# A change to a kernel

A Trainium2 kernel in Tile for eight cores. Each change is traced through the code before it is run; then its result is given, and at the end why.

## The inputs

From the reference program:

~~~python
D_MODEL = 1024
BATCH = 1
SEQ = 512
DEPTH = 1
CHUNK = 64
N_MIXERS = 2
N_GDN_LAYERS = (DEPTH + N_MIXERS - 1) // N_MIXERS
N_SB_LAYERS = DEPTH // N_MIXERS
GDN_HEAD_DIM = 128
GDN_QK_HEADS = D_MODEL // GDN_HEAD_DIM
GDN_V_HEADS = 2 * GDN_QK_HEADS
GDN_KEY_DIM = GDN_QK_HEADS * GDN_HEAD_DIM
GDN_VAL_DIM = GDN_V_HEADS * GDN_HEAD_DIM
GDN_CONV_DIM = 2 * GDN_KEY_DIM + GDN_VAL_DIM
GDN_IN_DIM = GDN_CONV_DIM + GDN_VAL_DIM + 2 * GDN_V_HEADS
CONV_WIDTH = 4
SB_HEAD_DIM = 64
SB_HEADS = D_MODEL // SB_HEAD_DIM
Q_BLOCK = 128
FFN_HIDDEN = -(-(8 * D_MODEL) // (3 * 256)) * 256
EPS = 1e-6
kernel_name = "hybrid_gdn_stickbreaking_trunk"
_drawn_inputs = setup_float32
def setup_float32(seed: int = 0) -> dict:
    key = jax.random.key(0)
    ks = jax.random.split(key, 20)
    nrm = jax.random.normal
    f32 = jnp.float32
    x = nrm(ks[0], (BATCH, SEQ, D_MODEL), f32)
    gdn_w_in = nrm(ks[1], (N_GDN_LAYERS, D_MODEL, GDN_IN_DIM), f32) * D_MODEL ** -0.5
    gdn_conv_w = nrm(ks[2], (N_GDN_LAYERS, GDN_CONV_DIM, CONV_WIDTH), f32) * CONV_WIDTH ** -0.5
    gdn_a_log = jnp.log(jax.random.uniform(ks[3], (N_GDN_LAYERS, GDN_V_HEADS), f32, 1.0, 16.0))
    dt = jnp.exp(jax.random.uniform(ks[4], (N_GDN_LAYERS, GDN_V_HEADS), f32,
                                    math.log(1e-3), math.log(1e-1)))
    gdn_dt_bias = dt + jnp.log(-jnp.expm1(-dt))
    gdn_norm_w = 1.0 + 0.02 * nrm(ks[5], (N_GDN_LAYERS, GDN_HEAD_DIM), f32)
    gdn_w_out = nrm(ks[6], (N_GDN_LAYERS, GDN_VAL_DIM, D_MODEL), f32) * GDN_VAL_DIM ** -0.5
    sb_w_qkv = nrm(ks[7], (N_SB_LAYERS, D_MODEL, 3 * D_MODEL), f32) * D_MODEL ** -0.5
    sb_w_o = nrm(ks[8], (N_SB_LAYERS, D_MODEL, D_MODEL), f32) * D_MODEL ** -0.5
    mix_norm_w = 1.0 + 0.02 * nrm(ks[9], (DEPTH, D_MODEL), f32)
    ffn_norm_w = 1.0 + 0.02 * nrm(ks[10], (DEPTH, D_MODEL), f32)
    ffn_w_gate = nrm(ks[11], (DEPTH, D_MODEL, FFN_HIDDEN), f32) * D_MODEL ** -0.5
    ffn_w_up = nrm(ks[12], (DEPTH, D_MODEL, FFN_HIDDEN), f32) * D_MODEL ** -0.5
    ffn_w_down = nrm(ks[13], (DEPTH, FFN_HIDDEN, D_MODEL), f32) * FFN_HIDDEN ** -0.5
    final_norm_w = 1.0 + 0.02 * nrm(ks[14], (D_MODEL,), f32)
    return {"x": x, "gdn_w_in": gdn_w_in, "gdn_conv_w": gdn_conv_w, "gdn_a_log": gdn_a_log,
            "gdn_dt_bias": gdn_dt_bias, "gdn_norm_w": gdn_norm_w, "gdn_w_out": gdn_w_out,
            "sb_w_qkv": sb_w_qkv, "sb_w_o": sb_w_o, "mix_norm_w": mix_norm_w,
            "ffn_norm_w": ffn_norm_w, "ffn_w_gate": ffn_w_gate, "ffn_w_up": ffn_w_up,
            "ffn_w_down": ffn_w_down, "final_norm_w": final_norm_w}
def setup_float32(seed=0):
    import zlib
    import numpy as np
    out = dict(_drawn_inputs(seed))
    spreads = {}
    factors = {'gdn_norm_w': 4.45, 'mix_norm_w': 2.993, 'ffn_norm_w': 4.415, 'final_norm_w': 2.871}
    for name, (base, spread) in spreads.items():
        noise = np.random.default_rng([zlib.crc32(name.encode()), seed]).standard_normal(out[name].shape)
        drawn = base * np.exp(spread * noise) if base else spread * noise
        out[name] = __import__('jax').numpy.asarray(drawn.astype(out[name].dtype))
    for name, factor in factors.items():
        out[name] = (out[name] * factor).astype(out[name].dtype)
    return out
def setup_inputs():
    return {k: jnp.asarray(v).astype(jnp.bfloat16) for k, v in setup_float32(0).items()}
~~~

## The kernel

This version passes the check below. Parts that the changes do not touch are left out, as marked.

~~~python
from concourse import mybir, masks
import concourse.bass as bass
from concourse.kernels.custom_comms import mesh
AF = mybir.ActivationFunctionType
ALU = mybir.AluOpType
BF = mybir.dt.bfloat16
F32 = mybir.dt.float32
G8 = [list(range(8))]
EPS = 1e-6
ALL = ("core_a", "core_b", "hbm")
def input_shard_spec():
    return {
        "ffn_w_gate": (None, None, ALL),
        "ffn_w_up": (None, None, ALL),
        "ffn_w_down": (None, ALL, None),
    }
def bc(ap, axis, n):
    a = ap.unsqueeze(axis)
    shp = list(a.shape)
    shp[axis] = n
    return a.broadcast_to(shp)
def kernel(tc, ins, outs):
    nc = tc.nc
    V, S, P, T = nc.vector, nc.scalar, nc.gpsimd, nc.tensor
    x = ins["x"][0]
    w_in = ins["gdn_w_in"][0].rearrange("(k p) n -> p k n", p=128)
    with tc.sbuf_pool(name="sb", bufs=1) as sb, tc.psum_pool(name="ps", bufs=8) as pp:
        def tl(shape, dt, name, tag=None):
            if tag:
                return sb.tile(shape, dt, name=name, tag=tag)
            return sb.tile(shape, dt, name=name)
        def bank(name, dt=F32, shape=None, tag="t"):
            return pp.tile(shape or [128, 512], dt, name=name, tag=tag, bufs={"t": 4, "f": 3, "s": 1}[tag])
        xt = [tl([128, 1024], BF, f"xt{n}", f"xt{n}") for n in range(4)]
        nrm = tl([17, 128], BF, "nrm")
        mxn = tl([8, 128], BF, "mxn")
        nc.sync.dma_start(xt[0][:], x[0:128, :])
        nc.sync.dma_start(mxn[:], ins["mix_norm_w"][0].rearrange("(k p) -> k p", p=128))
        for n in range(1, 4):
            nc.scalar.dma_start(xt[n][:], x[n * 128 : (n + 1) * 128, :])
        pid = nc.sync.partition_id()
        wk = tl([128, 8, 128], BF, "wk", "wk")
        wq = tl([128, 8, 128], BF, "wq", "wq")
        wv = tl([128, 8, 256], BF, "wv", "wv")
        wz = tl([128, 8, 256], BF, "wz", "wz")
        wba = tl([128, 8, 4], BF, "wba")
        cw = tl([128, 4, 4], BF, "cw")
        dt_b = tl([128, 2], BF, "dt_b")
        al_b = tl([128, 2], BF, "al_b")
        cv = ins["gdn_conv_w"][0]
        nc.sync.dma_start(wk[:], w_in[:, :, bass.ds(pid * 128 + 1024, 128)])
        nc.sync.dma_start(cw[:, 1, :], cv[bass.ds(pid * 128 + 1024, 128), :])
        nc.sync.dma_start(wba[:, :, 0:2], w_in[:, :, bass.ds(pid * 2 + 6144, 2)])
        nc.sync.dma_start(wba[:, :, 2:4], w_in[:, :, bass.ds(pid * 2 + 6160, 2)])
        nc.sync.dma_start(dt_b[:], ins["gdn_dt_bias"][0:1, bass.ds(pid * 2, 2)].partition_broadcast(128))
        nc.sync.dma_start(al_b[:], ins["gdn_a_log"][0:1, bass.ds(pid * 2, 2)].partition_broadcast(128))
        nc.sync.dma_start(wq[:], w_in[:, :, bass.ds(pid * 128, 128)])
        nc.sync.dma_start(cw[:, 0, :], cv[bass.ds(pid * 128, 128), :])
        nc.sync.dma_start(wv[:], w_in[:, :, bass.ds(pid * 256 + 2048, 256)])
        nc.sync.dma_start(cw[:, 2:4, :], cv[bass.ds(pid * 256 + 2048, 256), :].rearrange("(v p) j -> p v j", p=128))
        nc.sync.dma_start(wz[:], w_in[:, :, bass.ds(pid * 256 + 4096, 256)])
        nc.sync.dma_start(nrm[0:8, :], ins["ffn_norm_w"][0].rearrange("(k p) -> k p", p=128))
        nc.sync.dma_start(nrm[8:16, :], ins["final_norm_w"].rearrange("(k p) -> k p", p=128))
        nc.sync.dma_start(nrm[16:17, :], ins["gdn_norm_w"][0:1, :])
        xo = tl([64, 1024], BF, "xo")
        nc.sync.dma_start(xo[:], x[bass.ds(pid * 64, 64), :])
        wo = tl([128, 16, 1024], BF, "wo")
        for i in range(4):
# ... lines 69 to 72 left out
        nc.sync.dma_start(wg[:], ins["ffn_w_gate"][0].rearrange("(k p) n -> p k n", p=128))
        nc.sync.dma_start(wu[:], ins["ffn_w_up"][0].rearrange("(k p) n -> p k n", p=128))
        nc.sync.dma_start(wd[:, 0:2, :], ins["ffn_w_down"][0, 0:256, :].rearrange("(k p) n -> p k n", p=128))
        nc.sync.dma_start(wd[0:96, 2, :], ins["ffn_w_down"][0, 256:352, :])
        HS = [slice(0, 64), slice(64, 128)]
        E = mybir.EngineType
        v42 = lambda t: t.rearrange("p (n h) -> p n h", h=2)
        idb = tl([128, 128], BF, "idb")
        id32 = tl([128, 128], F32, "id32")
        mhalf = tl([128, 8], F32, "mhalf")
        U32 = tl([128, 128], F32, "U32")
        Ub = tl([128, 128], BF, "Ub")
        BD32 = tl([128, 128], F32, "BD32")
        Lb = tl([128, 128], BF, "Lb")
        half32 = tl([128, 2, 128], F32, "half32")
        mi = tl([128, 64], BF, "mi")
        ms = tl([128, 64], BF, "ms")
        U64 = tl([128, 64], BF, "U64")
        L64 = tl([128, 64], BF, "L64")
        ones = tl([128, 128], BF, "ones")
        warm = tl([128, 512], BF, "warm")
        nw = tl([128, 28], F32, "nw")
        hT = tl([128, 8, 512], BF, "hT", "big0")
        ssx = tl([128, 4], F32, "ssx")
        rx = tl([128, 4], F32, "rx")
        dg = tl([128, 4, 4, 128], BF, "dg")
        pj = tl([128, 4, 515], BF, "pj")
        rb = tl([128, 512], F32, "rb")
        psm = bank("psm", tag="s")
        pba = psm[:, 0:16].rearrange("p (n c) -> p n c", c=4)
        pst = psm[:, 32:64]
        def mkdg(eng, g):
            eng.tensor_tensor(dg[:, g], bc(idb[:], 1, 4), bc(cw[:, g, :], 2, 128), ALU.mult)
        def proj(gi, w, tag="f"):
            p = bank("pproj", tag=tag)
            for k in range(8):
                T.matmul(p[:], w[:, k, :], hT[:, k, :], start=(k == 0), stop=(k == 7))
            V.tensor_tensor(pj[:, gi, 3:515], p[:], rb[:], ALU.mult)
        def dummy(n):
            for _ in range(n):
                T.matmul(pwarm[:], warm[:, 0:128], warm[:], start=True, stop=True)
        b16 = tl([128, 128], BF, "b16")
        b32 = tl([128, 128], BF, "b32")
        def blockdiag(b, n):
            nb_ = 128 // n
            P.memset(b[:], 1.0)
            v = b[:].rearrange("p (a f) -> p a f", f=n)
            P.affine_select(out=v, in_=v, compare_op=ALU.is_ge, fill=0.0, base=0, pattern=[[-n, nb_], [0, n]], channel_multiplier=1)
            P.affine_select(out=v, in_=v, compare_op=ALU.is_ge, fill=0.0, base=n - 1, pattern=[[n, nb_], [0, n]], channel_multiplier=-1)
        with tc.manual_schedule(engines={E.PE, E.Activation, E.DVE, E.Pool}):
            S.preload_act_table_set("natural_log_exp_and_others")
            rxh = tl([128, 4], BF, "rxh")
            rxl = tl([128, 4], BF, "rxl")
            pwarm = bank("pwarm", tag="f")
            V.memset(warm[:], 0.0)
            V.memset(pj[:, :, 0:3], 0.0)
            masks.make_identity(nc, idb[:])
            P.memset(mhalf[:], -0.5)
            masks.make_identity(nc, id32[:])
            P.memset(U32[:], 1.0)
            P.affine_select(out=U32[:], in_=U32[:], compare_op=ALU.is_ge, fill=0.0, base=0, pattern=[[1, 128]], channel_multiplier=-1)
            P.memset(U32[0:64, 64:128], 0.0)
            P.tensor_copy(Ub[:], U32[:])
            P.memset(BD32[:], 0.0)
            P.memset(BD32[0:64, 0:64], 1.0)
            P.memset(BD32[64:128, 64:128], 1.0)
            P.memset(ones[:], 1.0)
            dummy(5)
            pnw = bank("pnw", BF, [128, 28], "f")
            T.transpose(pnw[:, 20:28], mxn[:], idb[0:8, 0:8])
            V.tensor_copy(nw[:, 20:28], pnw[:, 20:28])
            pt = {}
            for hf in range(2):
                for kk in range(2):
                    pt[hf, kk] = bank(f"pt{hf}{kk}", BF, [128, 4, 256])
            def xtr(n):
                for k in range(8):
                    T.transpose(pt[n // 2, k // 4][:, k % 4, (n % 2) * 128 : (n % 2) * 128 + 128], xt[n][:, k * 128 : (k + 1) * 128], idb[:])
            def xsq(n):
                junk = sb.tile([128, 1024], BF, name="junk", bufs=1)
                S.activation(junk[:], xt[n][:], AF.Square, scale=1.0 / 32, accum_out=ssx[:, n : n + 1])
            def xr(n):
                P.tensor_scalar(ssx[:, n : n + 1], ssx[:, n : n + 1], EPS, None, ALU.add)
                P.tensor_tensor(rx[:, n : n + 1], ssx[:, n : n + 1], mhalf[:, 0:1], ALU.pow)
            def xev(eng, hf, k):
                cs = slice(hf * 256, hf * 256 + 256)
                src = pt[hf, k // 4][:, k % 4, :]
                if eng is S:
                    S.activation(hT[:, k, cs], src, AF.Copy, scale=nw[:, 20 + k : 21 + k])
                else:
                    V.tensor_scalar(hT[:, k, cs], src, nw[:, 20 + k : 21 + k], None, ALU.mult)
            xtr(0)
            xtr(1)
            xsq(0)
            xr(0)
            P.tensor_tensor(Lb[:], BD32[:], U32[:], ALU.subtract)
            P.memset(mi[:], 0.0)
            P.memset(ms[:], 0.0)
            P.memset(half32[:], 0.0)
            P.memset(half32[0:64, 0, :], 1.0)
            P.memset(half32[64:128, 1, :], 1.0)
            for k in range(8):
                xev(V, 0, k)
            xsq(1)
            xr(1)
            for hs in HS:
                P.affine_select(out=mi[hs], in_=mi[hs], compare_op=ALU.is_ge, fill=-30000.0, base=0, pattern=[[1, 64]], channel_multiplier=-1)
            xtr(2)
            xtr(3)
            xsq(2)
            xr(2)
            dummy(2)
            for k in range(4):
                xev(V, 1, k)
            V.tensor_copy(rxh[:, 0:3], rx[:, 0:3])
            V.tensor_tensor(rxl[:, 0:3], rx[:, 0:3], rxh[:, 0:3], ALU.subtract)
            xsq(3)
            xr(3)
            for hs in HS:
                P.affine_select(out=ms[hs], in_=ms[hs], compare_op=ALU.is_gt, fill=-30000.0, base=0, pattern=[[-1, 64]], channel_multiplier=1)
            for hs in HS:
                P.tensor_copy(L64[hs], Lb[hs, hs])
                P.tensor_copy(U64[hs], Ub[hs, hs])
            for k in range(4, 8):
                xev(S, 1, k)
            V.tensor_copy(rxh[:, 3:4], rx[:, 3:4])
            V.tensor_tensor(rxl[:, 3:4], rx[:, 3:4], rxh[:, 3:4], ALU.subtract)
            mkdg(V, 1)
            pk_ = bank("pprojk", tag="f")
            prb = bank("prb", tag="f")
            def kproj(hf):
                cs = slice(hf * 256, hf * 256 + 256)
                for k in range(8):
                    T.matmul(pk_[:, cs], wk[:, k, :], hT[:, k, cs], start=(k == 0), stop=(k == 7))
            def baproj(hf):
                for n in (2 * hf, 2 * hf + 1):
                    for k in range(8):
                        T.matmul(pba[:, n, :], hT[:, k, n * 128 : (n + 1) * 128], wba[:, k, :], start=(k == 0), stop=(k == 7))
            def rbmm(ns):
                for n in ns:
                    T.matmul(prb[:, n * 128 : (n + 1) * 128], rxh[:, n : n + 1].broadcast_to([128, 128]), idb[:], start=True, stop=False)
                    T.matmul(prb[:, n * 128 : (n + 1) * 128], rxl[:, n : n + 1].broadcast_to([128, 128]), idb[:], start=False, stop=True)
            kproj(0)
            rbmm((0, 1, 2))
            baproj(0)
            kproj(1)
            baproj(1)
            rbmm((3,))
            u = tl([128, 2, 4, 2], F32, "u")
            V.tensor_tensor(u[:, 0], pba[:, :, 2:4], bc(rx[:], 2, 2), ALU.mult)
            V.scalar_tensor_tensor(u[:, 1], pba[:, :, 0:2], -1.0, bc(rx[:], 2, 2), ALU.mult, ALU.mult)
            V.tensor_tensor(u[:, 0], u[:, 0], bc(dt_b[:], 1, 4), ALU.add)
            uf = u[:].rearrange("p a n h -> p (a n h)")
            ua = tl([128, 16], F32, "ua")
# ... lines 227 to 234 left out
            S.activation(ua[:], ua[:], AF.Ln, bias=1.0)
            S.preload_act_table_set("exp_and_others")
            sp = tl([128, 16], F32, "sp")
            V.scalar_tensor_tensor(sp[:], uf, 0.0, ua[:], ALU.max, ALU.add)
            g = tl([128, 8], F32, "g")
            gb = tl([128, 8], BF, "gb")
            V.scalar_tensor_tensor(v42(gb[:]), v42(sp[:, 0:8]), -1.0, bc(eA[:], 1, 4), ALU.mult, ALU.mult)
            V.scalar_tensor_tensor(v42(g[:]), v42(sp[:, 0:8]), -1.0, bc(eA[:], 1, 4), ALU.mult, ALU.mult)
            gL = tl([128, 8, 64], BF, "gL")
            gU = tl([128, 8, 64], BF, "gU")
            st = tl([128, 7, 8], F32, "st")
            V.tensor_scalar(st[:, 5], sp[:, 8:16], -1.0, None, ALU.mult)
            V.tensor_tensor(gL[:], bc(L64[:], 1, 8), bc(gb[:], 2, 64), ALU.mult)
            blockdiag(b16, 16)
            blockdiag(b32, 32)
            P.tensor_tensor(gU[:], bc(U64[:], 1, 8), bc(gb[:], 2, 64), ALU.mult)
            pck = bank("pck")
            kth = tl([128, 512], F32, "kth")
            kT = tl([128, 512], BF, "kT")
            sqk = tl([128, 512], BF, "sqk")
            c0, c1 = slice(0, 256), slice(256, 512)
            bq = bank("pq")
            for k in range(4):
                T.matmul(bq[:], wq[:, k, :], hT[:, k, :], start=(k == 0), stop=False)
            for hf in range(2):
                cs = slice(hf * 256, hf * 256 + 256)
                for j in range(4):
                    T.matmul(pck[:, cs], dg[:, 1, j, :], pj[:, 1, hf * 256 + j : hf * 256 + j + 256], start=(j == 0), stop=(j == 3))
            pEs = bank("pEs", F32, [128, 8, 64])
            T.matmul(pEs[:], idb[:], bc(ms[:], 1, 8), start=True, stop=False)
            pEi = bank("pEi", F32, [128, 8, 64])
            T.matmul(pEi[:], idb[:], bc(mi[:], 1, 8), start=True, stop=False)
            for k in range(4, 6):
                T.matmul(bq[:], wq[:, k, :], hT[:, k, :], start=False, stop=False)
            T.matmul(pEs[:], Ub[:], gL[:], start=False, stop=True)
            for k in range(6, 8):
                T.matmul(bq[:], wq[:, k, :], hT[:, k, :], start=False, stop=(k == 7))
            ex = tl([128, 7, 8], F32, "ex")
            Es = tl([128, 8, 64], BF, "Es")
            Es2 = tl([128, 4, 2, 64], BF, "Es2")
            nb = tl([128, 8], F32, "nb")
            nbb = tl([128, 8], BF, "nbb")
            pKK = bank("pKK", F32, [128, 4, 64], "f")
            psk = psm[:, 96:100]
            rk2 = tl([128, 4], F32, "rk2")
            rk = tl([128, 4], F32, "rk")
            Ns = [tl([128, 4, 64], BF, f"N{i}") for i in range(2)]
            S.activation(nb[:], st[:, 5], AF.Exp)
            S.activation(kth[:, c0], pck[:, c0], AF.Tanh, scale=0.5)
            S.activation(kth[:, c1], pck[:, c1], AF.Tanh, scale=0.5)
            S.activation(Es[:], pEs[:], AF.Exp)
            V.tensor_scalar(nbb[:], nb[:], -1.0, None, ALU.mult)
            V.scalar_tensor_tensor(kT[:, c0], kth[:, c0], 1.0, pck[:, c0], ALU.add, ALU.mult)
            V.scalar_tensor_tensor(kT[:, c1], kth[:, c1], 1.0, pck[:, c1], ALU.add, ALU.mult)
            V.tensor_tensor(sqk[:, c0], kT[:, c0], kT[:, c0], ALU.mult)
            S.activation(sqk[:, c1], kT[:, c1], AF.Square)
            bv = [bank("pv0", tag="f"), None]
            def vproj(h, ks):
                for k in ks:
                    T.matmul(bv[h][:], wv[:, k, 128 * h : 128 * h + 128], hT[:, k, :], start=(k == 0), stop=(k == 7))
            for n in range(4):
                for c in range(2):
                    ks = kT[:, n * 128 + c * 64 : n * 128 + c * 64 + 64]
                    T.matmul(pKK[HS[c], n, :], ks, ks, start=True, stop=True)
            for n in range(4):
                T.matmul(psk[:, n : n + 1], sqk[:, n * 128 : (n + 1) * 128], ones[:, 0:1], start=True, stop=True)
            pkr = bank("pkr", BF, [128, 4, 128])
            for n in range(4):
                T.transpose(pkr[:, n, :], kT[:, n * 128 : (n + 1) * 128], idb[:])
            T.matmul(pst[:, 0:8], U32[:], g[:], start=True, stop=True)
            T.matmul(pst[:, 8:16], BD32[:], g[:], start=True, stop=True)
            T.matmul(pst[:, 16:24], half32[:, 0, :], g[:], start=True, stop=True)
            T.matmul(pst[:, 24:32], half32[:, 1, :], g[:], start=True, stop=True)
            T.matmul(pEi[:], Lb[:], gU[:], start=False, stop=True)
            vproj(0, range(0, 4))
            V.tensor_tensor(Es2[:, 0:2].rearrange("p n h j -> p (n h) j"), Es[:, 0:4], bc(nbb[:, 0:4], 2, 64), ALU.mult)
            V.tensor_scalar(rk2[:], psk[:], 4 * EPS, None, ALU.add)
            V.reciprocal(rk2[:], rk2[:])
            def mkN(i):
                for n in (2 * i, 2 * i + 1):
                    V.scalar_tensor_tensor(Ns[i][:, 2 * (n % 2) : 2 * (n % 2) + 2, :], bc(pKK[:, n, :], 1, 2), rk2[:, n : n + 1], Es2[:, n], ALU.mult, ALU.mult)
            mkN(0)
            V.tensor_tensor(Es2[:, 2:4].rearrange("p n h j -> p (n h) j"), Es[:, 4:8], bc(nbb[:, 4:8], 2, 64), ALU.mult)
            mkN(1)
            Ei = tl([128, 4, 2, 64], BF, "Ei")
            kr = tl([128, 4, 128], BF, "kr")
# ... lines 321 to 323 left out
            m64 = tl([128, 64], BF, "m64")
            exb = tl([128, 7, 8], BF, "exb")
            nbg = tl([128, 8], BF, "nbg")
            qraw = tl([128, 512], F32, "qraw")
            S.activation(qraw[:], bq[:], AF.Copy)
            S.activation(Ei[:].rearrange("p n h j -> p (n h) j"), pEi[:], AF.Exp)
            mplus = tl([128, 4], F32, "mplus")
            P.memset(mplus[:], 0.5)
            for hs in HS:
                P.tensor_copy(m16[hs], b16[hs, hs])
                P.tensor_copy(id64[hs], idb[hs, hs])
                P.tensor_tensor(m32[hs], b32[hs, hs], b16[hs, hs], ALU.subtract)
                P.tensor_tensor(m64[hs], ones[hs, hs], b32[hs, hs], ALU.subtract)
            mkdg(P, 0)
            def e_small():
                V.tensor_copy(st[:, 0:4, :].rearrange("p a b -> p (a b)"), pst[:, 0:32])
                V.tensor_tensor(st[:, 6], st[:, 0], st[:, 5], ALU.add)
                V.tensor_tensor(st[:, 4], st[:, 1], st[:, 0], ALU.subtract)
                S.activation(ex[:].rearrange("p a b -> p (a b)"), st[:].rearrange("p a b -> p (a b)"), AF.Exp)
                S.preload_act_table_set("silu_and_others")
                V.tensor_copy(exb[:].rearrange("p a b -> p (a b)"), ex[:].rearrange("p a b -> p (a b)"))
                V.scalar_tensor_tensor(v42(nbg[:]), v42(ex[:, 6]), -1.0, bc(rk2[:], 2, 2), ALU.mult, ALU.mult)
            def mm(out, lhsT, rhs, start=True, stop=True):
                for m in range(4):
                    for c in range(2):
                        T.matmul(out[HS[c], m, :], lhsT[HS[c], m, :], rhs[HS[c], m, :], start=start, stop=(start or m == 3))
            def pb(name, dt=F32):
                return bank(name, dt, [128, 4, 64])
            D = [dict(N=Ns[i]) for i in range(2)]
            kd = tl([128, 8, 128], BF, "kd")
            kbn = tl([128, 8, 128], BF, "kbn")
            def tstep(name, f, eng, add=None):
                def run():
                    ps_ = []
# ... lines 358 to 373 left out
            def first():
                ps_ = []
                for i in range(2):
# ... lines 377 to 384 left out
                    V.tensor_tensor(d["N16"][:], Ns[i][:], bc(m16[:], 1, 4), ALU.mult)
                    V.tensor_tensor(d["N16T"][:], pNT[:], bc(m16[:], 1, 4), ALU.mult)
                for i in range(2):
                    S.activation(D[i]["NT"][:], ps_[i][:], AF.Copy)
                for i in range(2):
                    d = D[i]
                    V.tensor_tensor(d["T1"][:], d["N16"][:], bc(id64[:], 1, 4), ALU.add)
                P.tensor_tensor(pj[:, 0, 3:515], qraw[:], rb[:], ALU.mult)
                for i in range(2):
                    P.tensor_tensor(D[i]["B32T"][:], D[i]["NT"][:], bc(m32[:], 1, 4), ALU.mult)
            def pool2():
                mkdg(P, 2)
                P.tensor_tensor(pj[:, 2, 3:515], vraw[0][:], rb[:], ALU.mult)
                mkdg(P, 3)
            def pool3():
                for i in range(2):
                    P.tensor_tensor(D[i]["B64T"][:], D[i]["NT"][:], bc(m64[:], 1, 4), ALU.mult)
                P.tensor_tensor(rk[:], rk2[:], mplus[:], ALU.pow)
                P.tensor_tensor(pj[:, 3, 3:515], vraw[1][:], rb[:], ALU.mult)
            def e_kd(m):
                S.activation(kd[:, m, :], kr[:, m // 2, :], AF.Copy, scale=ex[:, 4, m : m + 1])
            W1 = tl([128, 8, 128], BF, "W1")
            W2 = tl([128, 8, 64], BF, "W2")
            GT = tl([128, 8, 128], BF, "GT")
            BT = tl([128, 8, 64], BF, "BT")
            def mmw(p, lhsT, rhs, i, start=True):
                for m in range(4):
                    for c in range(2):
                        T.matmul(p[HS[c], m, :], lhsT[HS[c], m, :], rhs[HS[c], 4 * i + m, :], start=start, stop=(start or m == 3))
            def w1(i):
                p = bank("pW1", F32, [128, 4, 128])
                mmw(p, D[i]["T5"], kd, i)
                S.activation(W1[:, 4 * i : 4 * i + 2, :], p[:, 0:2], AF.Copy)
                V.tensor_copy(W1[:, 4 * i + 2 : 4 * i + 4, :], p[:, 2:4])
            def w2(i):
                p = pb("pW2")
                mmw(p, D[i]["T5"], ATf, i)
                S.activation(W2[:, 4 * i : 4 * i + 4, :], p[:], AF.Copy)
            def gt(i):
                p = bank("pGT", F32, [128, 4, 128])
                T.matmul(p[:], idb[:], W1[:, 4 * i : 4 * i + 4, :], start=True, stop=False)
                mmw(p, D[i]["X2"], W1, i, start=False)
                S.activation(GT[:, 4 * i : 4 * i + 2, :], p[:, 0:2], AF.Copy)
                V.tensor_copy(GT[:, 4 * i + 2 : 4 * i + 4, :], p[:, 2:4])
            def bt(i):
                p = pb("pBT")
                mmw(p, D[i]["X2"], W2, i)
                V.tensor_tensor(BT[:, 4 * i : 4 * i + 4, :], p[:], W2[:, 4 * i : 4 * i + 4, :], ALU.add)
# ... lines 433 to 450 left out
            AT = tl([128, 4, 2, 64], BF, "AT")
# ... lines 452 to 459 left out
            B = {}
            def u_qconv():
                B["pcq"] = p = bank("pcq", tag="f")
                for j in range(4):
                    T.matmul(p[:], dg[:, 0, j, :], pj[:, 0, j : j + 512], start=(j == 0), stop=(j == 3))
            def e_qconv():
                S.activation(qT[:], B["pcq"][:], AF.Silu)
# ... lines 467 to 476 left out
            def e_qk():
                S.activation(qk_s[:], B["pQK"][:], AF.Copy)
                S.activation(qr[:], B["pqr"][:], AF.Copy)
                P.tensor_tensor(sqq[:], qT[:], qT[:], ALU.mult)
                P.tensor_tensor(AT[:], bc(qk_s[:], 2, 2), Ei[:], ALU.mult)
            def u_psq():
                for n in range(4):
                    T.matmul(psm[:, 128 + n : 129 + n], sqq[:, n * 128 : (n + 1) * 128], ones[:, 0:1], start=True, stop=True)
# ... lines 485 to 489 left out
            vraw = [tl([128, 512], F32, f"vraw{h}") for h in range(2)]
            def e_v(h):
                S.activation(vraw[h][:], bv[h][:], AF.Copy)
            def u_v1(ks):
                def f():
                    if bv[1] is None:
                        bv[1] = bank("pv1", tag="f")
                    vproj(1, ks)
                return f
            def u_vconv(half):
                def f():
                    B["pvc", half] = p = bank("pvc", F32, [128, 2, 2, 128], "f")
                    for h in range(2):
                        for n2 in range(2):
                            n = half * 2 + n2
                            for j in range(4):
                                T.matmul(p[:, n2, h, :], pj[:, 2 + h, n * 128 + j : n * 128 + j + 128], dg[:, 2 + h, j, :], start=(j == 0), stop=(j == 3))
                return f
            def e_vconv(half):
                if half == 0:
                    V.tensor_tensor(v42(vsc[:]), v42(ex[:, 5]), bc(rk[:], 2, 2), ALU.mult)
                S.activation(vh[:, half * 2 : half * 2 + 2], B["pvc", half][:], AF.Silu)
                ms_ = slice(4 * half, 4 * half + 4)
                P.tensor_tensor(vb[:, ms_], vh[:, half * 2 : half * 2 + 2].rearrange("p n h d -> p (n h) d"), bc(vsc[:, ms_], 2, 128), ALU.mult)
            def u_z(n, part):
                def f():
                    if part == 0:
                        B["pz", n] = bank("pz", F32, [128, 256], "f")
                    for k in range(4 * part, 4 * part + 4):
                        T.matmul(B["pz", n][:], hT[:, k, n * 128 : (n + 1) * 128], wz[:, k, :], start=(k == 0), stop=(k == 7))
                return f
            def e_z(n):
                S.activation(sz[:, n, :], B["pz", n][:], AF.Silu, scale=rx[:, n : n + 1])
                P.tensor_tensor(sz[:, n, :], sz[:, n, :], sq[:, n : n + 1].broadcast_to([128, 256]), ALU.mult)
            nop = lambda: None
            def e0():
                S.activation(kr[:], pkr[:], AF.Copy)
                pool2()
            def u_nw():
                T.transpose(pnw[:, 0:17], nrm[:], idb[0:17, 0:17])
            def seq(*fs):
                def f():
                    for g_ in fs:
                        g_()
                return f
            kds = lambda *ms_: (lambda: [e_kd(m) for m in ms_])
            fill = [
                (lambda: vproj(0, range(4, 8)), e_small),
                (nop, seq(lambda: e_v(0), e0)),
                (u_v1(range(0, 4)), nop),
                (nop, kds(0, 1)),
                (u_qconv, e_qconv),
                (nop, kds(2, 3)),
                (u_v1(range(4, 8)), seq(lambda: e_v(1), pool3)),
                (u_qk, e_qk),
                (nop, kds(4, 5)),
                (u_vconv(0), nop),
                (nop, kds(6, 7)),
                (nop, nop),
                (u_vconv(1), nop),
            ]
            pend = nop
            for c_, (uu, ee) in zip(crit, fill):
                c_()
                pend()
# ... lines 555 to 557 left out
            QT = tl([128, 2, 8, 64], BF, "QT")
            MT = tl([128, 2, 8, 128], BF, "MT")
            def op_M(i, c, eng):
                p = bank("pMT", F32, [128, 4, 128])
                for m in range(4):
                    T.matmul(p[:, m, :], kbn[HS[c], 4 * i + m, :], GT[HS[c], 4 * i + m, :], start=True, stop=True)
                o_ = MT[:, c, 4 * i : 4 * i + 4, :]
                if eng is V:
                    V.tensor_copy(o_, p[:])
                else:
                    S.activation(o_, p[:], AF.Copy)
# ... lines 569 to 581 left out
            GV = {}
            def op_GV(ch):
                if ch > 6:
                    return
                n, c = ch // 2, ch % 2
                GV[ch] = p = bank("pGV", F32, [128, 2, 128])
                for h in range(2):
                    T.matmul(p[:, h, :], GT[HS[c], 2 * n + h, :], vb[HS[c], 2 * n + h, :], start=(h == 0), stop=(ch == 0 and h == 1))
            def chain(ch):
                n, c = ch // 2, ch % 2
                hist.append(list(Ss))
                if ch == 7:
                    return
                p = GV[ch]
                if ch > 0:
                    for h in range(2):
                        T.matmul(p[:, h, :], MT[:, c, 2 * n + h, :], Ss[h][:], start=False, stop=(h == 1))
                for h in range(2):
                    m = 2 * n + h
                    Sn = sb.tile([128, 128], BF, name=f"S{h}_{ch}")
                    if ch > 0:
                        V.scalar_tensor_tensor(Sn[:], Ss[h][:], ex[:, 2 + c, m : m + 1], p[:, h, :], ALU.mult, ALU.add)
                    else:
                        V.tensor_copy(Sn[:], p[:, h, :])
                    Ss[h] = Sn
                if ch >= 1:
                    op_GV(ch + 2)
# ... lines 609 to 618 left out
            def outa(n):
                po = B["po", n]
                for h in range(2):
                    m = 2 * n + h
                    jk = sb.tile([128, 128], BF, name="jk", bufs=2)
# ... lines 624 to 638 left out
            def dummy2(n):
                p = bank("pwarm2", tag="f")
                for _ in range(n):
                    T.matmul(p[:], warm[:, 0:128], warm[:], start=True, stop=True)
            P.tensor_tensor(kbn[:].rearrange("p (n h) d -> p n h d", h=2), bc(kr[:], 2, 2), bc(v42(nbg[:]), 3, 128), ALU.mult)
            P.tensor_tensor(dE[:], bc(id64[:], 1, 8), bc(exb[:, 0], 2, 64), ALU.mult)
            w1(0)
            e_vconv(0)
            w1(1)
            u_psq()
            gt(0)
            w2(0)
            z(0, 0)
            e_vconv(1)
            op_GV(0)
            op_GV(1)
            op_M(0, 1, V)
            op_M(0, 0, S)
            e_psq()
            z(0, 1)
            gt(1)
            u_nw()
            V.tensor_copy(nw[:, 0:17], pnw[:, 0:17])
            chain(0)
            op_GV(2)
            bt(0)
# ... lines 665 to 726 left out
            def normmm(j):
                for c in (2 * j, 2 * j + 1):
                    T.matmul(pn[:], ones[:], sqx[:, c, :], start=(c == 0), stop=(c == 7))
# ... lines 730 to 759 left out
        with tc.manual_schedule(engines={E.PE, E.Activation, E.DVE}):
            grp = []
            for i in range(3):
                for w in (wg, wu):
                    grp.append((i, w, bank("pgu", tag="t" if i < 2 else "f")))
            def gmm(i, w, p, ks):
                n = 128 if i < 2 else 96
                for k in ks:
                    T.matmul(p[0:n, :].rearrange("p (r t) -> p r t", t=64), w[:, k, i * 128 : i * 128 + n], h2A[k // 2][:, :, k % 2, :], start=(k == 0), stop=(k == 7))
# ... lines 769 to 772 left out
            def gate(i):
                n = 128 if i < 2 else 96
                gmm(*grp[2 * i], range(2, 8))
                tg = sb.tile([128, 512], F32, name="tg", bufs=1)
                sg_[i] = sb.tile([128, 512], BF, name="sg", bufs=1)
                sr_[i] = sb.tile([128, 512], BF, name="sr", bufs=2)
# ... lines 779 to 781 left out
            def up(i):
                n = 128 if i < 2 else 96
                gmm(*grp[2 * i + 1], range(2, 8))
                V.tensor_tensor(act[0:n, i, :], grp[2 * i + 1][2][0:n, :], sr_[i][0:n, :], ALU.mult)
# ... lines 786 to 860 left out
~~~

## The check

Each version is built for the chip and then run in the instruction-level simulator with its race detector on. The run must end, and the outputs must be finite and agree with the reference within bounds. A version can fail by a data race, a semaphore race, a deadlock, NaN or inf, wrong values, a read of memory that it has not written, or a refusal by the build. The simulator fills memory that was never written with NaN and refuses most reads of bytes that still belong to an earlier tile. Tile gives a tile its slot at its first write; tiles of one tag take their slots in the order in which the code first writes them, while other ready work may be reordered; a deadlock over slots is found when the kernel is built.

## Change 1, to the kernel above

~~~diff
--- before.py
+++ after.py
@@ -34,10 +34,9 @@
         xt = [tl([128, 1024], BF, f"xt{n}", f"xt{n}") for n in range(4)]
         nrm = tl([17, 128], BF, "nrm")
         mxn = tl([8, 128], BF, "mxn")
-        nc.sync.dma_start(xt[0][:], x[0:128, :])
-        nc.sync.dma_start(mxn[:], ins["mix_norm_w"][0].rearrange("(k p) -> k p", p=128))
-        for n in range(1, 4):
-            nc.scalar.dma_start(xt[n][:], x[n * 128 : (n + 1) * 128, :])
+        for n in range(4):
+            nc.sync.dma_start(xt[n][:], x[n * 128 : (n + 1) * 128, :])
+        nc.scalar.dma_start(mxn[:], ins["mix_norm_w"][0].rearrange("(k p) -> k p", p=128))
         pid = nc.sync.partition_id()
         wk = tl([128, 8, 128], BF, "wk", "wk")
         wq = tl([128, 8, 128], BF, "wq", "wq")
@@ -54,10 +53,10 @@
         nc.sync.dma_start(wba[:, :, 2:4], w_in[:, :, bass.ds(pid * 2 + 6160, 2)])
         nc.sync.dma_start(dt_b[:], ins["gdn_dt_bias"][0:1, bass.ds(pid * 2, 2)].partition_broadcast(128))
         nc.sync.dma_start(al_b[:], ins["gdn_a_log"][0:1, bass.ds(pid * 2, 2)].partition_broadcast(128))
+        nc.sync.dma_start(wv[:], w_in[:, :, bass.ds(pid * 256 + 2048, 256)])
+        nc.sync.dma_start(cw[:, 2:4, :], cv[bass.ds(pid * 256 + 2048, 256), :].rearrange("(v p) j -> p v j", p=128))
         nc.sync.dma_start(wq[:], w_in[:, :, bass.ds(pid * 128, 128)])
         nc.sync.dma_start(cw[:, 0, :], cv[bass.ds(pid * 128, 128), :])
-        nc.sync.dma_start(wv[:], w_in[:, :, bass.ds(pid * 256 + 2048, 256)])
-        nc.sync.dma_start(cw[:, 2:4, :], cv[bass.ds(pid * 256 + 2048, 256), :].rearrange("(v p) j -> p v j", p=128))
         nc.sync.dma_start(wz[:], w_in[:, :, bass.ds(pid * 256 + 4096, 256)])
         nc.sync.dma_start(nrm[0:8, :], ins["ffn_norm_w"][0].rearrange("(k p) -> k p", p=128))
         nc.sync.dma_start(nrm[8:16, :], ins["final_norm_w"].rearrange("(k p) -> k p", p=128))
@@ -78,13 +77,11 @@
         E = mybir.EngineType
         v42 = lambda t: t.rearrange("p (n h) -> p n h", h=2)
         idb = tl([128, 128], BF, "idb")
-        id32 = tl([128, 128], F32, "id32")
         mhalf = tl([128, 8], F32, "mhalf")
-        U32 = tl([128, 128], F32, "U32")
         Ub = tl([128, 128], BF, "Ub")
-        BD32 = tl([128, 128], F32, "BD32")
+        BDb = tl([128, 128], BF, "BDb")
         Lb = tl([128, 128], BF, "Lb")
-        half32 = tl([128, 2, 128], F32, "half32")
+        halfb = tl([128, 2, 128], BF, "halfb")
         mi = tl([128, 64], BF, "mi")
         ms = tl([128, 64], BF, "ms")
         U64 = tl([128, 64], BF, "U64")
@@ -128,19 +125,15 @@
             V.memset(pj[:, :, 0:3], 0.0)
             masks.make_identity(nc, idb[:])
             P.memset(mhalf[:], -0.5)
-            masks.make_identity(nc, id32[:])
-            P.memset(U32[:], 1.0)
-            P.affine_select(out=U32[:], in_=U32[:], compare_op=ALU.is_ge, fill=0.0, base=0, pattern=[[1, 128]], channel_multiplier=-1)
-            P.memset(U32[0:64, 64:128], 0.0)
-            P.tensor_copy(Ub[:], U32[:])
-            P.memset(BD32[:], 0.0)
-            P.memset(BD32[0:64, 0:64], 1.0)
-            P.memset(BD32[64:128, 64:128], 1.0)
+            P.memset(Ub[:], 1.0)
+            P.affine_select(out=Ub[:], in_=Ub[:], compare_op=ALU.is_ge, fill=0.0, base=0, pattern=[[1, 128]], channel_multiplier=-1)
+            P.memset(Ub[0:64, 64:128], 0.0)
+            P.memset(BDb[:], 0.0)
+            P.memset(BDb[0:64, 0:64], 1.0)
+            P.memset(BDb[64:128, 64:128], 1.0)
             P.memset(ones[:], 1.0)
             dummy(5)
             pnw = bank("pnw", BF, [128, 28], "f")
-            T.transpose(pnw[:, 20:28], mxn[:], idb[0:8, 0:8])
-            V.tensor_copy(nw[:, 20:28], pnw[:, 20:28])
             pt = {}
             for hf in range(2):
                 for kk in range(2):
@@ -162,30 +155,28 @@
                 else:
                     V.tensor_scalar(hT[:, k, cs], src, nw[:, 20 + k : 21 + k], None, ALU.mult)
             xtr(0)
+            T.transpose(pnw[:, 20:28], mxn[:], idb[0:8, 0:8])
+            V.tensor_copy(nw[:, 20:28], pnw[:, 20:28])
             xtr(1)
             xsq(0)
             xr(0)
-            P.tensor_tensor(Lb[:], BD32[:], U32[:], ALU.subtract)
+            P.tensor_tensor(Lb[:], BDb[:], Ub[:], ALU.subtract)
             P.memset(mi[:], 0.0)
             P.memset(ms[:], 0.0)
-            P.memset(half32[:], 0.0)
-            P.memset(half32[0:64, 0, :], 1.0)
-            P.memset(half32[64:128, 1, :], 1.0)
             for k in range(8):
                 xev(V, 0, k)
             xsq(1)
             xr(1)
-            for hs in HS:
-                P.affine_select(out=mi[hs], in_=mi[hs], compare_op=ALU.is_ge, fill=-30000.0, base=0, pattern=[[1, 64]], channel_multiplier=-1)
+            P.memset(halfb[:], 0.0)
+            P.memset(halfb[0:64, 0, :], 1.0)
+            P.memset(halfb[64:128, 1, :], 1.0)
             xtr(2)
             xtr(3)
             xsq(2)
             xr(2)
             dummy(2)
-            for k in range(4):
+            for k in range(5):
                 xev(V, 1, k)
-            V.tensor_copy(rxh[:, 0:3], rx[:, 0:3])
-            V.tensor_tensor(rxl[:, 0:3], rx[:, 0:3], rxh[:, 0:3], ALU.subtract)
             xsq(3)
             xr(3)
             for hs in HS:
@@ -193,10 +184,12 @@
             for hs in HS:
                 P.tensor_copy(L64[hs], Lb[hs, hs])
                 P.tensor_copy(U64[hs], Ub[hs, hs])
-            for k in range(4, 8):
+            for hs in HS:
+                P.affine_select(out=mi[hs], in_=mi[hs], compare_op=ALU.is_ge, fill=-30000.0, base=0, pattern=[[1, 64]], channel_multiplier=-1)
+            for k in range(5, 8):
                 xev(S, 1, k)
-            V.tensor_copy(rxh[:, 3:4], rx[:, 3:4])
-            V.tensor_tensor(rxl[:, 3:4], rx[:, 3:4], rxh[:, 3:4], ALU.subtract)
+            V.tensor_copy(rxh[:], rx[:])
+            V.tensor_tensor(rxl[:], rx[:], rxh[:], ALU.subtract)
             mkdg(V, 1)
             pk_ = bank("pprojk", tag="f")
             prb = bank("prb", tag="f")
@@ -213,11 +206,10 @@
                     T.matmul(prb[:, n * 128 : (n + 1) * 128], rxh[:, n : n + 1].broadcast_to([128, 128]), idb[:], start=True, stop=False)
                     T.matmul(prb[:, n * 128 : (n + 1) * 128], rxl[:, n : n + 1].broadcast_to([128, 128]), idb[:], start=False, stop=True)
             kproj(0)
-            rbmm((0, 1, 2))
             baproj(0)
             kproj(1)
+            rbmm((0, 1, 2, 3))
             baproj(1)
-            rbmm((3,))
             u = tl([128, 2, 4, 2], F32, "u")
             V.tensor_tensor(u[:, 0], pba[:, :, 2:4], bc(rx[:], 2, 2), ALU.mult)
             V.scalar_tensor_tensor(u[:, 1], pba[:, :, 0:2], -1.0, bc(rx[:], 2, 2), ALU.mult, ALU.mult)
@@ -238,6 +230,8 @@
             V.scalar_tensor_tensor(sp[:], uf, 0.0, ua[:], ALU.max, ALU.add)
             g = tl([128, 8], F32, "g")
             gb = tl([128, 8], BF, "gb")
+            gl = tl([128, 8], BF, "gl")
+            lb = tl([128, 2, 8], BF, "lb")
             V.scalar_tensor_tensor(v42(gb[:]), v42(sp[:, 0:8]), -1.0, bc(eA[:], 1, 4), ALU.mult, ALU.mult)
             V.scalar_tensor_tensor(v42(g[:]), v42(sp[:, 0:8]), -1.0, bc(eA[:], 1, 4), ALU.mult, ALU.mult)
             gL = tl([128, 8, 64], BF, "gL")
@@ -245,6 +239,9 @@
             st = tl([128, 7, 8], F32, "st")
             V.tensor_scalar(st[:, 5], sp[:, 8:16], -1.0, None, ALU.mult)
             V.tensor_tensor(gL[:], bc(L64[:], 1, 8), bc(gb[:], 2, 64), ALU.mult)
+            V.tensor_tensor(gl[:], g[:], gb[:], ALU.subtract)
+            V.tensor_copy(lb[:, 0], st[:, 5])
+            V.tensor_tensor(lb[:, 1], st[:, 5], lb[:, 0], ALU.subtract)
             blockdiag(b16, 16)
             blockdiag(b32, 32)
             P.tensor_tensor(gU[:], bc(U64[:], 1, 8), bc(gb[:], 2, 64), ALU.mult)
@@ -253,9 +250,11 @@
             kT = tl([128, 512], BF, "kT")
             sqk = tl([128, 512], BF, "sqk")
             c0, c1 = slice(0, 256), slice(256, 512)
-            bq = bank("pq")
-            for k in range(4):
-                T.matmul(bq[:], wq[:, k, :], hT[:, k, :], start=(k == 0), stop=False)
+            bv = [bank("pv0"), None]
+            def vproj(h, ks):
+                for k in ks:
+                    T.matmul(bv[h][:], wv[:, k, 128 * h : 128 * h + 128], hT[:, k, :], start=(k == 0), stop=(k == 7))
+            vproj(0, range(0, 4))
             for hf in range(2):
                 cs = slice(hf * 256, hf * 256 + 256)
                 for j in range(4):
@@ -264,34 +263,32 @@
             T.matmul(pEs[:], idb[:], bc(ms[:], 1, 8), start=True, stop=False)
             pEi = bank("pEi", F32, [128, 8, 64])
             T.matmul(pEi[:], idb[:], bc(mi[:], 1, 8), start=True, stop=False)
-            for k in range(4, 6):
-                T.matmul(bq[:], wq[:, k, :], hT[:, k, :], start=False, stop=False)
+            vproj(0, range(4, 6))
+            for i in range(2):
+                T.matmul(pEs[:], idb[:], bc(lb[:, i], 2, 64), start=False, stop=False)
             T.matmul(pEs[:], Ub[:], gL[:], start=False, stop=True)
-            for k in range(6, 8):
-                T.matmul(bq[:], wq[:, k, :], hT[:, k, :], start=False, stop=(k == 7))
+            for i, lh in enumerate((Ub[:], BDb[:], halfb[:, 0, :], halfb[:, 1, :])):
+                T.matmul(pst[:, 8 * i : 8 * i + 8], lh, gb[:], start=True, stop=False)
+                T.matmul(pst[:, 8 * i : 8 * i + 8], lh, gl[:], start=False, stop=True)
+            T.matmul(pEi[:], Lb[:], gU[:], start=False, stop=True)
+            vproj(0, range(6, 8))
             ex = tl([128, 7, 8], F32, "ex")
             Es = tl([128, 8, 64], BF, "Es")
-            Es2 = tl([128, 4, 2, 64], BF, "Es2")
-            nb = tl([128, 8], F32, "nb")
-            nbb = tl([128, 8], BF, "nbb")
             pKK = bank("pKK", F32, [128, 4, 64], "f")
             psk = psm[:, 96:100]
             rk2 = tl([128, 4], F32, "rk2")
             rk = tl([128, 4], F32, "rk")
             Ns = [tl([128, 4, 64], BF, f"N{i}") for i in range(2)]
-            S.activation(nb[:], st[:, 5], AF.Exp)
             S.activation(kth[:, c0], pck[:, c0], AF.Tanh, scale=0.5)
             S.activation(kth[:, c1], pck[:, c1], AF.Tanh, scale=0.5)
             S.activation(Es[:], pEs[:], AF.Exp)
-            V.tensor_scalar(nbb[:], nb[:], -1.0, None, ALU.mult)
+            V.tensor_copy(st[:, 0:4, :].rearrange("p a b -> p (a b)"), pst[:, 0:32])
+            V.tensor_tensor(st[:, 6], st[:, 0], st[:, 5], ALU.add)
+            V.tensor_tensor(st[:, 4], st[:, 1], st[:, 0], ALU.subtract)
             V.scalar_tensor_tensor(kT[:, c0], kth[:, c0], 1.0, pck[:, c0], ALU.add, ALU.mult)
             V.scalar_tensor_tensor(kT[:, c1], kth[:, c1], 1.0, pck[:, c1], ALU.add, ALU.mult)
             V.tensor_tensor(sqk[:, c0], kT[:, c0], kT[:, c0], ALU.mult)
             S.activation(sqk[:, c1], kT[:, c1], AF.Square)
-            bv = [bank("pv0", tag="f"), None]
-            def vproj(h, ks):
-                for k in ks:
-                    T.matmul(bv[h][:], wv[:, k, 128 * h : 128 * h + 128], hT[:, k, :], start=(k == 0), stop=(k == 7))
             for n in range(4):
                 for c in range(2):
                     ks = kT[:, n * 128 + c * 64 : n * 128 + c * 64 + 64]
@@ -301,20 +298,13 @@
             pkr = bank("pkr", BF, [128, 4, 128])
             for n in range(4):
                 T.transpose(pkr[:, n, :], kT[:, n * 128 : (n + 1) * 128], idb[:])
-            T.matmul(pst[:, 0:8], U32[:], g[:], start=True, stop=True)
-            T.matmul(pst[:, 8:16], BD32[:], g[:], start=True, stop=True)
-            T.matmul(pst[:, 16:24], half32[:, 0, :], g[:], start=True, stop=True)
-            T.matmul(pst[:, 24:32], half32[:, 1, :], g[:], start=True, stop=True)
-            T.matmul(pEi[:], Lb[:], gU[:], start=False, stop=True)
-            vproj(0, range(0, 4))
-            V.tensor_tensor(Es2[:, 0:2].rearrange("p n h j -> p (n h) j"), Es[:, 0:4], bc(nbb[:, 0:4], 2, 64), ALU.mult)
-            V.tensor_scalar(rk2[:], psk[:], 4 * EPS, None, ALU.add)
+            Esv = Es[:].rearrange("p (n h) j -> p n h j", h=2)
+            V.tensor_scalar(rk2[:], psk[:], -1.0, -4 * EPS, ALU.mult, ALU.add)
             V.reciprocal(rk2[:], rk2[:])
             def mkN(i):
                 for n in (2 * i, 2 * i + 1):
-                    V.scalar_tensor_tensor(Ns[i][:, 2 * (n % 2) : 2 * (n % 2) + 2, :], bc(pKK[:, n, :], 1, 2), rk2[:, n : n + 1], Es2[:, n], ALU.mult, ALU.mult)
+                    V.scalar_tensor_tensor(Ns[i][:, 2 * (n % 2) : 2 * (n % 2) + 2, :], bc(pKK[:, n, :], 1, 2), rk2[:, n : n + 1], Esv[:, n], ALU.mult, ALU.mult)
             mkN(0)
-            V.tensor_tensor(Es2[:, 2:4].rearrange("p n h j -> p (n h) j"), Es[:, 4:8], bc(nbb[:, 4:8], 2, 64), ALU.mult)
             mkN(1)
             Ei = tl([128, 4, 2, 64], BF, "Ei")
             kr = tl([128, 4, 128], BF, "kr")
@@ -325,8 +315,11 @@
             exb = tl([128, 7, 8], BF, "exb")
             nbg = tl([128, 8], BF, "nbg")
             qraw = tl([128, 512], F32, "qraw")
-            S.activation(qraw[:], bq[:], AF.Copy)
             S.activation(Ei[:].rearrange("p n h j -> p (n h) j"), pEi[:], AF.Exp)
+            S.activation(ex[:].rearrange("p a b -> p (a b)"), st[:].rearrange("p a b -> p (a b)"), AF.Exp)
+            S.preload_act_table_set("silu_and_others")
+            V.tensor_copy(exb[:].rearrange("p a b -> p (a b)"), ex[:].rearrange("p a b -> p (a b)"))
+            V.tensor_tensor(v42(nbg[:]), v42(ex[:, 6]), bc(rk2[:], 2, 2), ALU.mult)
             mplus = tl([128, 4], F32, "mplus")
             P.memset(mplus[:], 0.5)
             for hs in HS:
@@ -334,15 +327,8 @@
                 P.tensor_copy(id64[hs], idb[hs, hs])
                 P.tensor_tensor(m32[hs], b32[hs, hs], b16[hs, hs], ALU.subtract)
                 P.tensor_tensor(m64[hs], ones[hs, hs], b32[hs, hs], ALU.subtract)
-            mkdg(P, 0)
-            def e_small():
-                V.tensor_copy(st[:, 0:4, :].rearrange("p a b -> p (a b)"), pst[:, 0:32])
-                V.tensor_tensor(st[:, 6], st[:, 0], st[:, 5], ALU.add)
-                V.tensor_tensor(st[:, 4], st[:, 1], st[:, 0], ALU.subtract)
-                S.activation(ex[:].rearrange("p a b -> p (a b)"), st[:].rearrange("p a b -> p (a b)"), AF.Exp)
-                S.preload_act_table_set("silu_and_others")
-                V.tensor_copy(exb[:].rearrange("p a b -> p (a b)"), ex[:].rearrange("p a b -> p (a b)"))
-                V.scalar_tensor_tensor(v42(nbg[:]), v42(ex[:, 6]), -1.0, bc(rk2[:], 2, 2), ALU.mult, ALU.mult)
+            mkdg(P, 2)
+            mkdg(P, 3)
             def mm(out, lhsT, rhs, start=True, stop=True):
                 for m in range(4):
                     for c in range(2):
@@ -389,18 +375,27 @@
                 for i in range(2):
                     d = D[i]
                     V.tensor_tensor(d["T1"][:], d["N16"][:], bc(id64[:], 1, 4), ALU.add)
-                P.tensor_tensor(pj[:, 0, 3:515], qraw[:], rb[:], ALU.mult)
                 for i in range(2):
                     P.tensor_tensor(D[i]["B32T"][:], D[i]["NT"][:], bc(m32[:], 1, 4), ALU.mult)
-            def pool2():
-                mkdg(P, 2)
-                P.tensor_tensor(pj[:, 2, 3:515], vraw[0][:], rb[:], ALU.mult)
-                mkdg(P, 3)
+            def pool2(h):
+                P.tensor_tensor(pj[:, 2 + h, 3:515], vraw[h][:], rb[:], ALU.mult)
             def pool3():
                 for i in range(2):
                     P.tensor_tensor(D[i]["B64T"][:], D[i]["NT"][:], bc(m64[:], 1, 4), ALU.mult)
-                P.tensor_tensor(rk[:], rk2[:], mplus[:], ALU.pow)
-                P.tensor_tensor(pj[:, 3, 3:515], vraw[1][:], rb[:], ALU.mult)
+                P.tensor_scalar(rk[:], rk2[:], -1.0, None, ALU.mult)
+                P.tensor_tensor(rk[:], rk[:], mplus[:], ALU.pow)
+            def e_q():
+                S.activation(qraw[:], bq[0][:], AF.Copy)
+                mkdg(P, 0)
+                P.tensor_tensor(pj[:, 0, 3:515], qraw[:], rb[:], ALU.mult)
+            bq = []
+            def u_q(ks):
+                def f():
+                    if not bq:
+                        bq.append(bank("pq", tag="f"))
+                    for k in ks:
+                        T.matmul(bq[0][:], wq[:, k, :], hT[:, k, :], start=(k == 0), stop=(k == 7))
+                return f
             def e_kd(m):
                 S.activation(kd[:, m, :], kr[:, m // 2, :], AF.Copy, scale=ex[:, 4, m : m + 1])
             W1 = tl([128, 8, 128], BF, "W1")
@@ -524,8 +519,8 @@
             nop = lambda: None
             def e0():
                 S.activation(kr[:], pkr[:], AF.Copy)
-                pool2()
             def u_nw():
+                pnw = B["pnw"] = bank("pnw2", BF, [128, 28], "f")
                 T.transpose(pnw[:, 0:17], nrm[:], idb[0:17, 0:17])
             def seq(*fs):
                 def f():
@@ -534,19 +529,19 @@
                 return f
             kds = lambda *ms_: (lambda: [e_kd(m) for m in ms_])
             fill = [
-                (lambda: vproj(0, range(4, 8)), e_small),
-                (nop, seq(lambda: e_v(0), e0)),
-                (u_v1(range(0, 4)), nop),
-                (nop, kds(0, 1)),
+                (u_v1(range(0, 3)), seq(lambda: e_v(0), lambda: pool2(0), e0)),
+                (u_v1(range(3, 6)), nop),
+                (u_v1(range(6, 8)), nop),
+                (nop, seq(lambda: e_v(1), lambda: pool2(1), pool3)),
+                (u_q(range(0, 3)), kds(0, 1)),
+                (u_vconv(0), lambda: e_vconv(0)),
+                (u_q(range(3, 8)), seq(e_q, kds(2, 3))),
+                (nop, kds(4, 5)),
+                (u_vconv(1), seq(lambda: e_vconv(1), kds(6, 7))),
+                (nop, nop),
                 (u_qconv, e_qconv),
-                (nop, kds(2, 3)),
-                (u_v1(range(4, 8)), seq(lambda: e_v(1), pool3)),
+                (nop, nop),
                 (u_qk, e_qk),
-                (nop, kds(4, 5)),
-                (u_vconv(0), nop),
-                (nop, kds(6, 7)),
-                (nop, nop),
-                (u_vconv(1), nop),
             ]
             pend = nop
             for c_, (uu, ee) in zip(crit, fill):
@@ -643,13 +638,11 @@
             P.tensor_tensor(kbn[:].rearrange("p (n h) d -> p n h d", h=2), bc(kr[:], 2, 2), bc(v42(nbg[:]), 3, 128), ALU.mult)
             P.tensor_tensor(dE[:], bc(id64[:], 1, 8), bc(exb[:, 0], 2, 64), ALU.mult)
             w1(0)
-            e_vconv(0)
             w1(1)
             u_psq()
             gt(0)
             w2(0)
             z(0, 0)
-            e_vconv(1)
             op_GV(0)
             op_GV(1)
             op_M(0, 1, V)
@@ -658,7 +651,7 @@
             z(0, 1)
             gt(1)
             u_nw()
-            V.tensor_copy(nw[:, 0:17], pnw[:, 0:17])
+            V.tensor_copy(nw[:, 0:17], B["pnw"][:, 0:17])
             chain(0)
             op_GV(2)
             bt(0)
~~~

### Trace

**Step 1. Hunks in the diff's order.**
- Loads: all four `xt` go on sync, `mxn` on scalar. `wv` and `cw[:, 2:4]` precede `wq` and `cw[:, 0]`.
- Constants: `id32`, `U32`, `BD32`, `half32` go. `Ub` is built in place; `BDb` and `halfb` are bf16.
- `pnw` is transposed after `xtr(0)`. `mi` and `halfb` are built at other points. DVE takes five second-half `xev`, ACT three. `rxh`/`rxl` are made whole; `rbmm` runs once.
- New `gl`, `lb`. `pv0` takes tag "t" in `pq`'s old place; `pEs` gets two `lb` products; `pst` becomes hi/lo pairs. `nb`, `nbb`, `Es2` go.
- `rk2` turns negative; `mkN`, `nbg`, `rk` follow. `e_small` is inlined.
- `pool2(h)`, `e_q`, `u_q` are new; `pq` takes tag "f"; `fill` is reordered; `e_vconv` moves into it; `u_nw` gets a bank `pnw2`.

**Step 2. Is each mask written before use, with the old value?** `Ub` is 1, keeps j−p ≥ 0, then `P.memset(Ub[0:64, 64:128], 0.0)`: what `U32` held. `Lb = BDb - Ub` is strictly lower per block. Only 0, 1 and −1 occur, exact in bf16. `L64`/`U64` are copied after `Lb`. `halfb` is filled before `pst` reads it, `mi` before `pEi`. All these Pool operands are SBUF. No printed reader of a deleted name remains; unseen lines cannot be judged.

**Step 3. Can the later `pnw` transpose lock up?** PE runs `xtr(0)`, the transpose, `xtr(1)`. DVE's `nw` copy waits for the transpose, and `xev(V, 0, 0)` follows it. PE's transpose needs only `mxn` and `idb`, so there is no cycle.

**Step 4. Do DVE and ACT now collide in `pt[1,1]`?** DVE reads k=4 and ACT k=5..7 from one bank. The Trainium skill's PSUM page counts even read against read as a collision. Tile's bank-level dependencies serialise two engines on one bank of a tensor; both reads go through Tile, so ACT follows DVE. `xsq(3)` precedes ACT's `xev`, and `xr(3)` needs only it, so DVE's `rxh` copy gets its input.

**Step 5. Tag "f", three slots.** First writes: `pwarm`, `pnw`, `pprojk`, `prb`, `pKK`, `pv1`, `pq`, `pvc`0, `pvc`1, `pcq`. `prb` is fourth: `pnw` is finished after the `nw` copy and `pwarm` after `dummy(2)`, both earlier. `pKK` takes a further freed bank. `pv1` lives from fill 0 to `e_v(1)`; `pq` from fill 4 to `e_q`; `pvc`0 overlaps `pq`. That is two live at a time in the middle, within three. `pcq` comes after those are evacuated.

`pnw2`: formerly `pnw` held one slot until exactly this point, so the others had to fit in two. Now `pnw2` holds one slot only from `u_nw` to the next DVE copy. It adds nothing to that maximum.

**Step 6. Tag "t", four slots.** `pt00`, `pt01`, `pt10`, `pt11`, then `pv0`, `pck`, `pEs`, `pEi`, `pkr`. `pv0` to `pEi` replace the four `pt` banks, freed by `xev`. `pkr` is the fifth: `pck` is free after `kT[:, c1]`, `pEs` after `Es`; both instructions precede PE's need and wait on nothing later.

Then `pv0` and `pkr` stay live until the first `ee`, run after the second `crit` step. Two banks remain for `first` and that step. `first` shows one `ps_` entry for each of two i, all read by DVE and ACT instructions issued earlier than the next step's. Two banks fit that pattern. Previously three were free at this point. Does an unseen `run` hold three? Its body is left out; nothing printed shows more than two.

**Step 7. Accumulation groups.** In `psm`, each `pst` column range gets `gb` with start and at once `gl` without; no other start in that bank falls between. `baproj` groups are complete by then. `pEs`: `ms` start, two `lb`, then `gL` stop, all over the full 512 columns. `lb[:, i]` is [128, 8], broadcast to [128, 8, 64]. `pv0`: k 0..3, 4..5, 6..7, start at 0, stop at 7. `pq`: 0..2, then 3..7. `pv1`: 0..2, 3..5, 6..7. Each group is whole and, while it is open, alone in its bank.

**Step 8. Algebra.** `st[:, 5]` is log β, so Exp of `pEs + lb` yields β·Es, at index m = 2n+h as `nbb` had it. `Esv[:, n]` is [128, 2, 64]. `rk2 = 1/(-psk - 4 EPS)` carries the minus sign formerly in `nbb`: first term −β·Es·K/(s+4ε), unchanged. `nbg` loses its −1.0 because `rk2` has it. `rk` negates before `pow`, so the square root has a positive base. Hi/lo splits of `g` and log β keep about 16 bits.

**Step 9. Does `ex` read unwritten rows?** Rows 0..3 come from `pst`, 4 and 6 from DVE, 5 earlier. All precede the Exp. It issues before `preload_act_table_set("silu_and_others")`, and printed ACT work afterwards is Copy or Silu. DVE's `st` copy waits on PE's `pst`, which needs `gb`, `gl` and masks, all earlier. `pKK` needs `kT` later. No cycle.

**Step 10. Fill by hand, thirteen entries as before.** The printed loop runs `c_()`, then the previous `ee`; `uu` is in the omitted tail.
- Trip 1: `e_v(0)` reads `pv0`, complete. `pool2(0)` writes `pj[:, 2]`; `kr` is written.
- Trip 4: `e_v(1)` after `pv1`'s k=7; `pool2(1)` writes `pj[:, 3]`; `pool3` writes `rk`.
- Trip 5: `kds(0, 1)` reads `kr`; `u_vconv(0)` reads `pj` 2, 3 and `dg` 2, 3, made before the loop by Pool.
- Trip 6: `e_vconv(0)` reads `rk` and `ex`, both written.
- Trip 7: `e_q` after `u_q(range(3, 8))`; it writes `dg` 0 and `pj` 0 before `u_qconv` at 10.
- Trip 11: `e_qconv` writes `qT` before `u_qk` at 12.

The last entry's `e_qk` must run after the loop; the old last `ee` was `nop`. Lines 555 to 557 are omitted, and whether they end with a `pend()` cannot be read there. `vsc`, `vh`, `vb` must likewise exist before trip 6; their definitions are also omitted. Neither shows a fault.

**Step 11. `e_vconv` moved earlier.** `vb` is read first by `op_GV(0)`, long after. `kds(6, 7)` fills the last `kd` in trip 9, before `w1`. Pool's `vb` multiply reads `vh`, `vsc`, SBUF only. This closes at once.

**Step 12. Weighing.** No printed line gives a fault. The riskiest access is the post-loop `e_qk`, which feeds `sqq` and `AT`; no printed line closes it. Next are the two spare "t" banks under `pv0` and `pkr`, closed by `seq(lambda: e_v(0), lambda: pool2(0), e0)` as far as the steps use two. The sign flip closes at every printed reader of `rk2`. The forecast is a pass, with the doubt resting on omitted lines.

Verdict before the run: it passes the check (chance of passing: 84 in 100).

### Result

The version passed the check.

## Why change 1 passed

A near version deadlocked:

~~~text
concourse.bass_interp.DeadlockException: Deadlock detected!
Tile pcq_845 (needed by I-846, InstMatmult from kernel.py::459) is waiting for a slot of tag 'f' of pool 'ps' (bufs=3); all of that tag's slots are held by pnw_196, pvc_687, pvc_782.
If the tiles on a line above must be live at the same time, raise bufs= for their tag or give some of them another tag.
Core 0, ins I-847, InstMatmult from kernel.py::459 deadlocked waiting for instruction I-846, InstMatmult from kernel.py::459 to start in instruction I-847
Core 0, ins I-848, InstMatmult from kernel.py::459 deadlocked waiting for instruction I-847, InstMatmult from kernel.py::459 to start in instruction I-848
[cut]
~~~

From that version to this one:

~~~diff
--- before.py
+++ after.py
@@ -521,4 +521,5 @@
                 S.activation(kr[:], pkr[:], AF.Copy)
             def u_nw():
+                pnw = B["pnw"] = bank("pnw2", BF, [128, 28], "f")
                 T.transpose(pnw[:, 0:17], nrm[:], idb[0:17, 0:17])
             def seq(*fs):
@@ -534,8 +535,8 @@
                 (nop, seq(lambda: e_v(1), lambda: pool2(1), pool3)),
                 (u_q(range(0, 3)), kds(0, 1)),
-                (u_vconv(0), nop),
+                (u_vconv(0), lambda: e_vconv(0)),
                 (u_q(range(3, 8)), seq(e_q, kds(2, 3))),
                 (nop, kds(4, 5)),
-                (u_vconv(1), kds(6, 7)),
+                (u_vconv(1), seq(lambda: e_vconv(1), kds(6, 7))),
                 (nop, nop),
                 (u_qconv, e_qconv),
@@ -638,5 +639,4 @@
             P.tensor_tensor(dE[:], bc(id64[:], 1, 8), bc(exb[:, 0], 2, 64), ALU.mult)
             w1(0)
-            e_vconv(0)
             w1(1)
             u_psq()
@@ -644,5 +644,4 @@
             w2(0)
             z(0, 0)
-            e_vconv(1)
             op_GV(0)
             op_GV(1)
@@ -653,5 +652,5 @@
             gt(1)
             u_nw()
-            V.tensor_copy(nw[:, 0:17], pnw[:, 0:17])
+            V.tensor_copy(nw[:, 0:17], B["pnw"][:, 0:17])
             chain(0)
             op_GV(2)
~~~

The deciding place is tag "f", with three slots, when `u_qconv` first writes `pcq`. The change puts both `u_vconv` calls ahead of `u_qconv` in `fill`, so both `pvc` banks are taken first.

The near version kept `e_vconv(0)` and `e_vconv(1)` after the loop, and `u_nw` wrote the early `pnw` again. The message shows the result: `pcq_845` waits for a slot while `pnw_196`, `pvc_687` and `pvc_782` hold all three. The `pvc` reads come after the loop, on ACT behind `e_qconv`, which reads `pcq`; `pnw` waits for `u_nw`'s transpose, which stands on PE behind the `pcq` matmuls. Nothing can therefore move.

In this version `lambda: e_vconv(0)` and `seq(lambda: e_vconv(1), kds(6, 7))` read both `pvc` banks before `u_qconv`. `pnw = B["pnw"] = bank("pnw2", BF, [128, 28], "f")` ends the first `pnw` at the copy of columns 20:28, so its slot returns early too. Whether either half alone would suffice was not run.

The rule that fits the message is that a tile keeps its slot until its last access; the check section adds that a slot cycle is found at build. The earlier passing kernel held `pnw` just as long and read `pvc` just as late, but `(u_qconv, e_qconv)` stood before both `u_vconv` calls, so `pcq` was read first.

On a chip. No chip run of this version is shown, and a pass in the simulator leaves that open.

The trace in hindsight. The forecast was right. Step 5 decided it: it ends the first `pnw` at the `nw` copy and has `pcq` come "after those are evacuated". It never names the moved `e_vconv` calls as what frees the `pvc` banks, and step 11 passes that move off with "closes at once".

Step 10 counts its trips from 0, and on that count "Trip 5" for `u_vconv(0)`, "`u_qconv` at 10" and "`u_qk` at 12" are right. The order it concludes stands. Step 2 is false in one detail: no −1 occurs in these masks, because `Ub` has no 1 outside the blocks of `BDb`, so `Lb` holds only 0 and 1; that they are exact in bf16 stands.

Steps 6 and 10 leaned on left-out lines: `run`'s use of tag "t", the last `ee`, and the definitions of `vsc`, `vh` and `vb`. The pass settles these doubts for the simulator.

To carry over. When work that fills PSUM banks is moved ahead of another user of the same tag, list every tile of that tag still awaiting its last access at the new tile's first write, including an early tile written again much later. Then check that the reads freeing enough slots are issued before that write.
